# A change to a kernel

A Trainium2 kernel in Tile. Each change is traced through the code before it is run; then its result is given, and at the end why.

## The inputs

From the reference program:

~~~python
D_MODEL = 1024
BATCH = 1
SEQ = 512
DEPTH = 1
HEAD_DIM = 128
HEADS_PER_GROUP = 4
DILATED_GROUPS = ((128, 1), (512, 4), (2048, 16))
N_GROUPS = 3
N_ATTN_HEADS = N_GROUPS * HEADS_PER_GROUP
ATTN_QKV_WIDTH = N_ATTN_HEADS * HEAD_DIM
ATTN_OUT_WIDTH = HEADS_PER_GROUP * HEAD_DIM
BAND_BLOCK = 128
LRU_WIDTH = D_MODEL
LRU_HEADS = 4
LRU_HEAD_DIM = LRU_WIDTH // LRU_HEADS
CONV_WIDTH = 4
LRU_C = 8.0
D_FF = 2816
REL_BUCKETS = 32
REL_MAX_DISTANCE = 2048
NORM_EPS = 1e-6
N_BRANCHES = 2
W_IN_COLS = 3 * ATTN_QKV_WIDTH + 2 * LRU_WIDTH + N_BRANCHES * D_MODEL
kernel_name = "hybrid_dilated_attn_rglru_macaron"
_drawn_inputs = setup_inputs
def setup_inputs(seed: int = 0) -> dict:
    key = jax.random.key(seed)
    ks = jax.random.split(key, 32)
    f32 = jnp.float32
    def w(k, shape, fan_in):
        return jax.random.normal(k, shape, f32) * (fan_in ** -0.5)
    def gain(k):
        return 1.0 + 0.05 * jax.random.normal(k, (DEPTH, D_MODEL), f32)
    a0 = jax.random.uniform(ks[20], (DEPTH, LRU_WIDTH), f32, 0.9, 0.999)
    s = a0 ** (1.0 / LRU_C)
    a_param = jnp.log(s) - jnp.log1p(-s)
    return {
        "x": jax.random.normal(ks[0], (BATCH, SEQ, D_MODEL), f32),
        "ffn1_norm_pre": gain(ks[1]),
        "ffn1_norm_post": gain(ks[2]),
        "ffn1_w_gate": w(ks[3], (DEPTH, D_MODEL, D_FF), D_MODEL),
        "ffn1_w_up": w(ks[4], (DEPTH, D_MODEL, D_FF), D_MODEL),
        "ffn1_w_down": w(ks[5], (DEPTH, D_FF, D_MODEL), D_FF),
        "mix_norm_pre": gain(ks[6]),
        "mix_norm_post": gain(ks[7]),
        "w_in": w(ks[8], (DEPTH, D_MODEL, W_IN_COLS), D_MODEL),
        "rel_bias_table": 0.2 * jax.random.normal(ks[9], (REL_BUCKETS, N_ATTN_HEADS), f32),
        "conv_w": w(ks[10], (DEPTH, CONV_WIDTH, LRU_WIDTH), CONV_WIDTH),
        "conv_b": 0.02 * jax.random.normal(ks[11], (DEPTH, LRU_WIDTH), f32),
        "lru_w_x": w(ks[12], (DEPTH, LRU_HEADS, LRU_HEAD_DIM, LRU_HEAD_DIM), LRU_HEAD_DIM),
        "lru_b_x": 0.02 * jax.random.normal(ks[13], (DEPTH, LRU_HEADS, LRU_HEAD_DIM), f32),
        "lru_w_a": w(ks[14], (DEPTH, LRU_HEADS, LRU_HEAD_DIM, LRU_HEAD_DIM), LRU_HEAD_DIM),
        "lru_b_a": 0.02 * jax.random.normal(ks[15], (DEPTH, LRU_HEADS, LRU_HEAD_DIM), f32),
        "lru_a_param": a_param,
        "w_attn_branch": w(ks[16], (DEPTH, ATTN_OUT_WIDTH, D_MODEL), ATTN_OUT_WIDTH),
        "w_rec_branch": w(ks[17], (DEPTH, LRU_WIDTH, D_MODEL), LRU_WIDTH),
        "w_out": w(ks[18], (DEPTH, D_MODEL, D_MODEL), D_MODEL),
        "ffn2_norm_pre": gain(ks[21]),
        "ffn2_norm_post": gain(ks[22]),
        "ffn2_w_gate": w(ks[23], (DEPTH, D_MODEL, D_FF), D_MODEL),
        "ffn2_w_up": w(ks[24], (DEPTH, D_MODEL, D_FF), D_MODEL),
        "ffn2_w_down": w(ks[25], (DEPTH, D_FF, D_MODEL), D_FF),
    }
def setup_inputs(seed=0):
    import zlib
    import numpy as np
    out = dict(_drawn_inputs(seed))
    spreads = {}
    factors = {'lru_b_x': 8.0, 'lru_b_a': 8.0, 'ffn2_norm_post': 3.566}
    for name, (base, spread) in spreads.items():
        noise = np.random.default_rng([zlib.crc32(name.encode()), seed]).standard_normal(out[name].shape)
        drawn = base * np.exp(spread * noise) if base else spread * noise
        out[name] = __import__('jax').numpy.asarray(drawn.astype(out[name].dtype))
    for name, factor in factors.items():
        out[name] = (out[name] * factor).astype(out[name].dtype)
    return out
~~~

## The kernel

This version passes the check below. Parts that the changes do not touch are left out, as marked.

~~~python
import math
from contextlib import ExitStack
import numpy as np
import concourse.bass as bass
import concourse.tile as tile
from concourse import mybir
from concourse._compat import with_exitstack
F32 = mybir.dt.float32
F32R = mybir.dt.float32r
AF = mybir.ActivationFunctionType
ALU = mybir.AluOpType
AX = mybir.AxisListType
P = 128
T = 512
# ... lines 15 to 21 stand in the diff
HB = 256
RAW_W = 2048
NEG = -1.0e30
AHEAD = 100
EVAC = 200
# ... lines 27 to 41 stand in the diff
            plan.append((("in", 12 + g * 4 + h), 1024))
        plan.append((("in", 24 + h), 1024))
        if h % 2 == 0:
            for g in (1, 2):
                for k4 in range(2):
                    plan.append((("v", g, h // 2, k4), 1024))
    ffn(1)
    del plan[:4]
    for k in range(KC):
        plan.insert(k, (("start", k), 512))
    for h in range(NH):
        qkv(h)
    for c in range(KC):
        plan.append((("in", 52 + c), 1024))
    for m in range(KC):
        plan.append((("attn", m), 512))
    for h in range(NH):
        for c in (2 * h, 2 * h + 1):
            plan.append((("in", 36 + c), 1024))
        for c in (2 * h, 2 * h + 1):
            plan.append((("in", 44 + c), 1024))
        plan.append((("lru", h), 1024))
        for c in GATE1[h]:
            plan.append((("in", 60 + c), 1024))
    for m in range(KC):
        plan.append((("rec", m), 1024))
    for m in range(KC):
        plan.append((("out", m), 1024))
    ffn(2)
    return plan
def stream_groups():
    groups, cur, w = [], [], 0
    for key, width in stream_plan():
        if w + width > RAW_W or (cur and cur[0][0][0] == "start"):
            groups.append(cur)
            cur, w = [], 0
        cur.append((key, w, width))
        w += width
    groups.append(cur)
# ... lines 81 to 83 left out
for _n, _w in (("g1a", 8), ("g1b", 8), ("gma", 8), ("gmb", 8), ("g2a", 8), ("g2b", 8),
               ("cw", 32), ("cb", 8), ("bx", 8), ("ba", 8), ("ap", 8)):
    SMALL[_n] = (_o, _w)
    _o += _w
SMALL_W = _o
CONST_W = 2 * 128 + 4
@with_exitstack
def hybrid_layer(ctx: ExitStack, tc: tile.TileContext, xT: bass.AP, wst: bass.AP, small: bass.AP,
                 consts: bass.AP, bias: bass.AP, out: bass.AP):
# ... lines 93 to 110 stand in the diff
    ident = cst[:, 0:P]
    same = cst[:, P:2 * P]
    msk = cst[:, 2 * P:2 * P + 4]
    DVE.memset(ones, 1.0)
# ... lines 115 to 124 stand in the diff
            w = grp[-1][1] + grp[-1][2]
            raw = wpool.tile([P, RAW_W], F32, name="raw", tag="raw", bufs=2)
            src = bass.AP(tensor=wst.tensor, offset=wst.offset + state["off"], ap=[[w, P], [1, w]])
            nc.sync.dma_start(raw[:, :w], src)
            state["raw"] = raw
            state["off"] += w * P
        k, o, w = grp[i]
        assert k == key, (k, key)
        src = state["raw"][:, o:o + w]
        if i + 1 == len(grp):
# ... lines 135 to 160 stand in the diff
        return wt[:, :n * P].rearrange("p (k c) -> p k c", c=P)
    def split(dh, dl, src):
        ACT.activation(dh, src, AF.Copy)
        DVE.tensor_sub(dl, src, dh.bitcast(F32))
    def acc_ps():
        return psum.tile([P, T], F32, name="acc", tag="acc", bufs=5)
    def aux_ps():
        return psum.tile([P, T], F32, name="aux", tag="aux", bufs=3)
    def tmp(name):
        return tpool.tile([P, T], F32, name=name, tag="t")
    def mm3(ps, wh, wl, xh, xl, first, last):
        PE.matmul(ps, wh, xh, start=first, stop=False)
# ... lines 173 to 193 stand in the diff
    def halves(sl):
        return (sl,) if sl.stop - sl.start == HB else HALVES
    def ntile(name, bufs):
        return npool.tile([P, HB], F32, name=name, tag=name, bufs=bufs)
    def sq_add(acc, src, sl, first, apart=False):
        for s in halves(sl):
            if first:
                ACT.activation(acc[:, s], src(s), AF.Square)
            else:
                q = ntile("sq", 2)
                ACT.activation(q, src(s), AF.Square)
                if apart:
                    return q
                DVE.tensor_add(acc[:, s], acc[:, s], q)
    def rstd(acc, r, sl, extra=None):
        for s in halves(sl):
            ps = aux_ps()[:, :HB]
            PE.matmul(ps, ones, acc[:, s], start=True, stop=extra is None)
            if extra is not None:
                PE.matmul(ps, ones, extra, start=False, stop=True)
            v, y = ntile("v", 2), ntile("y", 2)
            ACT.activation(y, ps, AF.Abs_reciprocal_sqrt, bias=eps, scale=1.0 / D)
            DVE.tensor_scalar(v, ps, 1.0 / D, EPS, op0=ALU.mult, op1=ALU.add)
            DVE.tensor_mul(v, v, y)
            DVE.scalar_tensor_tensor(v, v, -0.5, y, op0=ALU.mult, op1=ALU.mult)
            DVE.scalar_tensor_tensor(r[:, s], v, 1.5, y, op0=ALU.add, op1=ALU.mult)
    def warm(acc):
# ... lines 221 to 241 stand in the diff
        tails = {}
        for m in range(KC - nl):
            ps = acc_ps()
            gemm(ps, fetch(key(m)), x)
            evac(m, ps, FULL)
            sq_add(acc, lambda s: facc[:, m, s], FULL, m == 0)
# ... lines 248 to 254 stand in the diff
                gemm(ps, wts[m - KC + nl], x, sl)
                evac(m, ps, sl)
                last = sq_add(acc, lambda s: facc[:, m, s], sl, m == 0, end and m == KC - 1)
                ACT.activation(facc[:, m, sl], facc[:, m, sl], AF.Copy, scale=gain(gi, m))
                tails[sl.start] = last
                if m == KC - nl and sl.start:
                    rstd(acc, rp, HALVES[0], tails[0])
        for sl in HALVES:
            if sl.start:
                rstd(acc, rp, sl, tails[HB])
            for m in range(KC):
                if m % 2 == 0:
                    residual(rp, m, sl)
                nxt(sl, m)
# ... lines 269 to 314 stand in the diff
    for _ in range(WARM):
        PE.matmul(wu[:, :P], ones, ones, start=True, stop=True)
    wts = fetch_start()
    first = [acc_ps() for _ in range(4)]
    for k in range(KC):
        wh, wl, raw = wts[k]
        pre_norm(u1, "g1a", k, FULL)
# ... lines 322 to 328 stand in the diff
        o, w = SMALL[nm]
        DVE.tensor_scalar(ghalf[:, i * 8:i * 8 + 8], sm[:, o:o + w], 0.5, None, op0=ALU.mult)
    nc.sync.dma_start(cst, consts)
    um = [None]
    r2 = npool.tile([P, T], F32, name="r", tag="r", bufs=2)
# ... lines 334 to 347 stand in the diff
            return ap.rearrange("q (b p r) -> q p b r", b=4, p=4)
        def pbr(ap):
            return ap.rearrange("q (p b r) -> q p b r", p=4, b=4)
        def evac(t, ps, g):
            if g == 0:
                DVE.tensor_mul(nat(t), pbr(ps), pbr(r2))
            else:
                DVE.tensor_mul(t, ps, r2)
        rcol = apool.tile([P, 4], F32, name="rcol")
        vpair = {}
        def values_pair(i):
            for g in (1, 2):
                pss = [acc_ps().rearrange("q (b c) -> q b c", b=2) for _ in range(2)]
                for k4 in range(2):
                    wh, wl = (t.rearrange("p (k c) -> p k c", k=4) for t in fetch(("v", g, i, k4)))
                    for kk in range(4):
                        k = 4 * k4 + kk
                        for b in range(4):
# ... lines 366 to 372 stand in the diff
                    ACT.activation(vpair[g][:, b, :], pss[b // 2][:, b % 2, :], AF.Copy, scale=rcol[:, b:b + 1])
        def qkv(hd, first=None):
            q, k, v, keys = [], [], [], []
            for g in range(NG):
                keys += [("in", g * 4 + hd), ("in", 12 + g * 4 + hd)]
            pss = gemm_first(keys[:4], um) if first else []
            if first:
                pt = aux_ps()
                for b in range(4):
                    PE.transpose(pt[:, b * P:(b + 1) * P], r2[:, b * P:(b + 1) * P], ident)
                ACT.activation(rcol, pt.rearrange("q (b c) -> q b c", b=4)[:, :, 0], AF.Copy)
            for i in range(6):
                if i < len(pss):
# ... lines 386 to 392 stand in the diff
                (q, k)[i % 2].append(t)
            ps = acc_ps()
            gemm(ps, fetch(("in", 24 + hd)), um)
            vn = apool.tile([P, T], F32, name="vn", tag="vn", bufs=1)
            evac(vn, ps, 0)
            pt = aux_ps()
            for b in range(4):
                PE.transpose(pt[:, b * P:(b + 1) * P], vn[:, b * P:(b + 1) * P], ident)
            v0 = apool.tile([P, 4, P], F32, name="v0", tag="v0", bufs=2)
            ACT.activation(v0, pt.rearrange("q (b c) -> q b c", b=4), AF.Copy)
            if hd % 2 == 0:
                values_pair(hd // 2)
            cs = slice(hd % 2 * P, hd % 2 * P + P)
# ... lines 406 to 408 left out
        scale = 1.0 / math.sqrt(P)
        def attend(hd, heads):
            q, k, vt = heads
            bs = apool.tile([P, 512], F32, name="bs", tag="bs", bufs=1)
            nc.sync.dma_start(bs, bias[hd])
            st = apool.tile([P, 2, NG, 4], F32, name="st", tag="st", bufs=2)
            stn = apool.tile([P, 2, 4], F32, name="stn", tag="stn", bufs=2)
            p0 = [facc[:, 0, :], facc[:, 1, :]]
            sp = [aux_ps(), aux_ps()]
            PE.matmul(sp[0][:, 0:128], q[0][:, 0:P], k[0][:, 0:P], start=True, stop=True)
# ... lines 419 to 478 left out
            w0 = apool.tile([P, 4, 1], F32, name="w0", tag="w0", bufs=2)
            exchange(w0, e[:, 0:1, :], 1)
            def transposed(i, blocks):
                ps, o = aux_ps(), 0
                for b in blocks:
                    PE.transpose(ps[:, o:o + P], b, ident)
                    o += P
                t = facc[:, i, :]
                ACT.activation(t[:, :o], ps[:, :o], AF.Copy)
                return t
            pts = []
            for g in (1, 2):
                pv = pg[g - 1]
                DVE.tensor_mul(pv, pv, e[:, g, :, None].to_broadcast([P, 4, P]))
                pts.append(transposed(3 + g, [pv[:, b, :] for b in range(4)]))
            for b in range(4):
                DVE.tensor_scalar(win[b], win[b], w0[:, b, :], None, op0=ALU.mult)
            ta = transposed(6, [p0[0][:, i * P:(i + 1) * P] for i in range(3)])
            tb = transposed(7, [p0[1][:, i * P:(i + 1) * P] for i in range(4)])
            om = aux_ps()
            for g in (1, 2):
                for b in range(4):
                    PE.matmul(om[:, b * P:(b + 1) * P], vt[g][:, b, :], pts[g - 1][:, b * P:(b + 1) * P],
                              start=g == 1 and b == 0, stop=False, skip_group_check=True)
            on = pbr(om)
            for i, (b, j) in enumerate(((0, 0), (1, 0), (1, 1), (2, 1), (2, 2), (3, 2), (3, 3))):
# ... lines 505 to 512 stand in the diff
                qkvs[hd + 1] = qkv(hd + 1)
        apool_cm.__exit__(None, None, None)
        for c in range(KC):
            ps = acc_ps()
            gemm(ps, fetch(("in", 52 + c)), um)
            DVE.tensor_mul(facc[:, c, :], ps, r2)
            ACT.activation(facc[:, c, :], facc[:, c, :], AF.Sigmoid)
        for c in range(KC):
            ps = acc_ps()
            gemm(ps, fetch(("attn", c)), attn)
# ... lines 523 to 529 stand in the diff
        def s8(name):
            return lpool.tile([P, 8], F32, name=name)
        o, w = SMALL["ap"]
        av = sm[:, o:o + w]
        na, ab, ex, zz, z2, po = (s8(n) for n in ("na", "ab", "ex", "zz", "z2", "po"))
        sp4, sp8 = s8("sp4"), s8("sp8")
        DVE.tensor_scalar(na, av, -1.0, None, op0=ALU.mult)
        DVE.tensor_tensor(ab, av, na, op=ALU.min)
        ACT.activation(ex, ab, AF.Exp)
        DVE.tensor_scalar(zz, ex, 2.0, None, op0=ALU.add)
# ... lines 540 to 547 left out
        DVE.tensor_scalar(na, na, 0.0, None, op0=ALU.max)
        DVE.scalar_tensor_tensor(po, po, 2.0, na, op0=ALU.mult, op1=ALU.add)
        DVE.tensor_scalar(sp4, po, 4.0, None, op0=ALU.mult)
        DVE.tensor_scalar(sp8, po, -8.0, None, op0=ALU.mult)
# ... lines 552 to 554 left out
            return ap.rearrange("q (p i) -> q p i", p=4)
        for hd in range(NH):
            xcs, xch, xcl, gel = [], [], [], []
            for j in range(2):
                c = 2 * hd + j
                ps = acc_ps()
                gemm(ps, fetch(("in", 36 + c)), um)
                xr = lpool.tile([P, 3 + T], F32, name="xr", tag="xr", bufs=2)
# ... lines 563 to 569 stand in the diff
                        DVE.scalar_tensor_tensor(xc, xr[:, t:t + T], col("cw", t * 8 + c), xc,
                                                 op0=ALU.mult, op1=ALU.add)
                    split(xh, xl, xc)
                xcs.append(xc)
                xch.append(xh)
                xcl.append(xl)
            for j in range(2):
                c = 2 * hd + j
                ps = acc_ps()
                gemm(ps, fetch(("in", 44 + c)), um)
                ge = lpool.tile([P, T], F32, name="ge", tag="ge", bufs=2)
                with tc.high_priority(offset=EVAC):
                    DVE.tensor_mul(ge, ps, r2)
                ACT.activation(ge, ge, AF.Gelu_apprx_tanh)
                gel.append(ge)
            wh, wl = fetch(("lru", hd))
            a_ = wh.rearrange("p (w i c) -> p w i c", w=2, i=2)
            b_ = wl.rearrange("p (w i c) -> p w i c", w=2, i=2)
            gates = []
            for j in range(2):
                c = 2 * hd + j
                gs = []
                for w, bn in ((1, "ba"), (0, "bx")):
                    ps = aux_ps()
                    for i in range(2):
                        js = slice(j * P, (j + 1) * P)
                        mm3(ps, a_[:, w, i, js], b_[:, w, i, js], xch[i], xcl[i], i == 0, i == 1)
                    g = lpool.tile([P, T], F32, name="gt", tag="gt", bufs=4)
                    ACT.activation(g, ps, AF.Sigmoid, bias=col(bn, c))
                    gs.append(g)
                gates.append(gs)
            for j in range(2):
                c = 2 * hd + j
                ga, gx = gates[j]
                th, r0 = tmp("th"), tmp("r0")
                ACT.activation(th, ga, AF.Tanh, scale=sp4[:, c:c + 1])
                ACT.activation(r0, ga, AF.Exp, scale=sp8[:, c:c + 1])
                ACT.activation(r0, r0, AF.Copy, bias=0.5, scale=0.5)
                DVE.scalar_tensor_tensor(ga, th, 1.0, r0, op0=ALU.add, op1=ALU.mult)
                DVE.scalar_tensor_tensor(r0, ga, 2.0, r0, op0=ALU.subtract, op1=ALU.mult)
                DVE.tensor_mul(ga, th, r0)
                ACT.activation(ga, ga, AF.Copy, bias=1.0, scale=2.0)
                ACT.activation(th, th, AF.Sqrt)
                DVE.scalar_tensor_tensor(th, th, -2.0, r0, op0=ALU.mult, op1=ALU.mult)
                DVE.tensor_mul(gx, gx, xcs[j])
# ... lines 615 to 621 stand in the diff
                with tc.high_priority(offset=EVAC):
# ... lines 623 to 648 stand in the diff
    large = np.minimum(large, 31)
    return np.where(dist < 16, dist, large)
def _bias(table):
    n = np.arange(P)
    off = 4 * (n % 32) + n // 32
    s0 = off[:, None] + P - np.concatenate([off, off + P])[None, :]
    i = np.arange(P)
    s1 = i[:, None] - i[None, :]
# ... lines 657 to 659 left out
    res = np.empty((NH, P, 512), np.float32)
    for hd in range(NH):
        for g, (sl, s, d, m) in enumerate(((slice(0, 256), s0, 1, m0), (slice(256, 384), s1, 4, m1),
                                           (slice(384, 512), s1, 4, m2))):
            vals = table[:, g * 4 + hd][_bucket(np.maximum(s, 0) * d)]
            res[hd, :, sl] = np.where(m, vals, np.float32(NEG))
    return res
def _consts():
    c = np.zeros((P, CONST_W), np.float32)
    c[:, 0:P] = np.eye(P, dtype=np.float32)
    j = np.arange(P)
    c[:, P:2 * P] = j[:, None] % 32 == j[None, :] % 32
    c[j, 2 * P + j // 32] = 1.0
    return c
def _cols(w, c0, n=P):
    return w[:, c0:c0 + n].reshape(-1, P, n).transpose(1, 0, 2)
def _block(key, a):
    kind = key[0]
    if kind in ("gate", "up"):
        return _cols(a[f"ffn{key[1]}_w_{kind}"], key[2] * P)
# ... lines 680 to 685 stand in the diff
        return _cols(a["w_in"][key[3] * 512:(key[3] + 1) * 512], 3072 + key[1] * 512 + key[2] * 256, 256)
    if kind == "start":
        k = key[1]
        rows = slice(k * P, (k + 1) * P)
        return np.stack([a["ffn1_w_" + n][rows, f * P:(f + 1) * P] for f in (0, 1) for n in ("gate", "up")], 1)
    if kind == "lru":
        w = np.stack([a["lru_w_x"][key[1]], a["lru_w_a"][key[1]]])
        return w.reshape(2, 2, P, 256).transpose(2, 0, 1, 3)
    return _cols(a[{"attn": "w_attn_branch", "rec": "w_rec_branch", "out": "w_out"}[kind]], key[1] * P)
def kernel(**inputs):
# ... lines 696 to 698 left out
    x = np.asarray(inputs["x"])[0]
    a = {k: np.asarray(v) for k, v in inputs.items()}
    a = {k: (v if k in ("x", "rel_bias_table") else v[0]) for k, v in a.items()}
    xT = np.ascontiguousarray(x.reshape(P, 4, D).transpose(2, 1, 0).reshape(KC, P, T))
    parts = []
    for grp in stream_groups():
        parts.append(np.concatenate([_block(k, a).reshape(P, w) for k, _, w in grp], axis=1).reshape(-1))
    wst = np.concatenate(parts)
    def cols(v):
        return np.asarray(v).reshape(-1, KC, P).transpose(2, 0, 1).reshape(P, -1)
    small = np.concatenate([cols(a[k]) for k in (
        "ffn1_norm_pre", "ffn1_norm_post", "mix_norm_pre", "mix_norm_post", "ffn2_norm_pre", "ffn2_norm_post",
        "conv_w", "conv_b", "lru_b_x", "lru_b_a", "lru_a_param")], axis=1)
# ... lines 712 to 714 left out
    args = [nc.dram_tensor(n, v.shape, mybir.dt.from_np(v.dtype), kind="ExternalInput").ap()
            for n, v in arrays.items()]
    args.append(nc.dram_tensor("out_0_dram", (KC, P, T), F32, kind="ExternalOutput").ap())
# ... lines 718 to 723 left out
~~~

## The check

Each version is built for the chip and then run in the instruction-level simulator with its race detector on. The run must end, and the outputs must be finite and agree with the reference within bounds. A version can fail by a data race, a semaphore race, a deadlock, NaN or inf, wrong values, a read of memory that it has not written, or a refusal by the build. The simulator fills memory that was never written with NaN and refuses most reads of bytes that still belong to an earlier tile. Tile gives a tile its slot at its first write; tiles of one tag take their slots in the order in which the code first writes them, while other ready work may be reordered; a deadlock over slots is found when the kernel is built.

## Change 1, to the kernel above

~~~diff
--- before.py
+++ after.py
@@ -15,7 +15,8 @@
 D = 1024
 KC = D // P
 NF = 22
-FF_PARTS = ((0, 8), (8, 16), (16, 22))
+FF_PARTS = ((0, 4), (4, 8), (8, 12), (12, 16), (16, 22))
+NSTD = 3
 NG = 3
 NH = 4
 EPS = 1e-6
@@ -27,15 +28,33 @@
 NFIRST = 5
 WARM = 10
 GATE1 = ((), (0, 1), (2, 3), (4, 5, 6, 7))
+def ffn_order():
+    order = [("std", f) for f in range(NSTD)] + [("prep", NSTD)]
+    for a, (f0, f1) in enumerate(FF_PARTS):
+        fs = range(max(f0, NSTD), f1)
+        for i, f in enumerate(fs):
+            if f + 1 < NF:
+                order.append(("prep", f + 1))
+            n = len(fs)
+            ms = range(-(-KC * i // n), -(-KC * (i + 1) // n)) if a else ()
+            order.append(("prod", f, a - 1, tuple(ms)))
+    return order
+def down_width(a):
+    return (FF_PARTS[a][1] - FF_PARTS[a][0]) * P
 def stream_plan():
     plan = []
     def ffn(n):
-        for a, (f0, f1) in enumerate(FF_PARTS):
-            for f in range(f0, f1):
-                plan.append((("gate", n, f), 1024))
-                plan.append((("up", n, f), 1024))
-            for m in range(KC):
-                plan.append((("down", n, a, m), (f1 - f0) * P))
+        for ev in ffn_order():
+            if ev[0] == "std":
+                plan.append((("gate", n, ev[1]), 1024))
+                plan.append((("up", n, ev[1]), 1024))
+            elif ev[0] == "prep":
+                plan.append((("gu", n, ev[1]), 2048))
+            else:
+                for m in ev[3]:
+                    plan.append((("down", n, ev[2], m), down_width(ev[2])))
+        for m in range(KC):
+            plan.append((("down", n, len(FF_PARTS) - 1, m), down_width(len(FF_PARTS) - 1)))
     def qkv(h):
         for g in range(NG):
             plan.append((("in", g * 4 + h), 1024))
@@ -93,18 +112,25 @@
     nc = tc.nc
     DVE, ACT, PE = nc.vector, nc.scalar, nc.tensor
     cpool = ctx.enter_context(tc.tile_pool(name="cpool", bufs=1))
+    bpool = ctx.enter_context(tc.tile_pool(name="bpool", bufs=6))
     wpool = ctx.enter_context(tc.tile_pool(name="wpool", bufs=4))
-    tpool = ctx.enter_context(tc.tile_pool(name="tpool", bufs=5))
+    tpool = ctx.enter_context(tc.tile_pool(name="tpool", bufs=4))
     npool = ctx.enter_context(tc.tile_pool(name="npool", bufs=1))
-    upool = ctx.enter_context(tc.tile_pool(name="upool", bufs=1))
     psum = ctx.enter_context(tc.tile_pool(name="psum", bufs=1, space=bass.MemoryType.PSUM))
+    dpool = ctx.enter_context(tc.tile_pool(name="dpool", bufs=1, space=bass.MemoryType.DRAM))
     sm = cpool.tile([P, SMALL_W], F32, name="sm")
     cst = cpool.tile([P, CONST_W], F32, name="cst")
     ones = cpool.tile([P, P], F32, name="ones")
     eps = cpool.tile([P, 1], F32, name="eps")
-    h = cpool.tile([P, KC, T], F32, name="h")
     facc = cpool.tile([P, KC, T], F32, name="facc")
     ghalf = cpool.tile([P, 16], F32, name="ghalf")
+    hs = {}
+    def new_h():
+        hs["t"] = [bpool.tile([P, 4, T], F32, name="h", tag="b") for _ in range(2)]
+    def hm(m, sl=slice(0, T)):
+        return hs["t"][m // 4][:, m % 4, sl]
+    def hpair(m, sl):
+        return hs["t"][m // 4][:, m % 4:m % 4 + 2, sl]
     def col(name, i):
         o, w = SMALL[name]
         return sm[:, o + i:o + i + 1]
@@ -115,10 +141,7 @@
     DVE.memset(eps, EPS)
     groups = stream_groups()
     state = {"g": 0, "i": 0, "off": 0, "raw": None}
-    def fetch(key, wp=None):
-        with tc.high_priority(offset=AHEAD if wp is None else 0):
-            return fetch_(key, wp)
-    def fetch_(key, wp):
+    def raw_of(key):
         g, i = state["g"], state["i"]
         grp = groups[g]
         if i == 0:
@@ -135,26 +158,34 @@
             state["g"], state["i"] = g + 1, 0
         else:
             state["i"] = i + 1
-        wh, wl = wtile(wp)
-        split(wh[:, :w], wl[:, :w], src)
-        return wh, wl
-    def wtile(wp=None):
-        wp = wp or wpool
-        return wp.tile([P, 1024], F32R, name="wh", tag="wh"), wp.tile([P, 1024], F32R, name="wl", tag="wl")
+        return src
+    def fetch(key, slot=None):
+        with tc.high_priority(offset=AHEAD if slot is None else 0):
+            src = raw_of(key)
+            w = src.shape[-1]
+            t = slot() if slot else w8() if w > 512 else w4()
+            split(t[:, 0, :w], t[:, 1, :w], src)
+            return t[:, 0, :w], t[:, 1, :w]
+    def w8():
+        return wpool.tile([P, 2, 1024], F32R, name="w8", tag="w8", bufs=4)
+    def w4():
+        return wpool.tile([P, 2, 512], F32R, name="w4", tag="w4", bufs=3)
+    def big(shape, dt=F32R):
+        return bpool.tile(shape, dt, name="big", tag="b")
     def fetch_start():
         raws = [wpool.tile([P, RAW_W], F32, name="raw", tag="raw", bufs=2) for _ in range(2)]
         wts = []
         for k in range(KC):
-            nc.sync.dma_start(h[:, k, :], xT[k])
+            nc.sync.dma_start(hm(k), xT[k])
             if k == 0:
                 nc.sync.dma_start(sm, small)
             raw = raws[k // 4][:, (k % 4) * 512:(k % 4) * 512 + 512]
             nc.sync.dma_start(raw, bass.AP(tensor=wst.tensor, offset=wst.offset + k * 512 * P,
                                            ap=[[512, P], [1, 512]]))
             if k % 2 == 0:
-                wt = wtile()
+                wt = w8()
             o = (k % 2) * 512
-            wts.append((wt[0][:, o:o + 512], wt[1][:, o:o + 512], raw))
+            wts.append((wt[:, 0, o:o + 512], wt[:, 1, o:o + 512], raw))
         state["g"], state["off"] = KC, KC * 512 * P
         return wts
     def k128(wt, n=8):
@@ -173,21 +204,24 @@
         PE.matmul(ps, wh, xl, start=False, stop=False)
         PE.matmul(ps, wl, xh, start=False, stop=last)
     class Act:
-        def __init__(self, t, n):
-            self.hi, self.lo, self.n = t[:, :n, :], t[:, n:2 * n, :], n
+        def __init__(self, hi, lo):
+            self.hi, self.lo, self.n = hi, lo, len(hi)
+    def act_big(name):
+        ts = [big([P, 2, 2, T]) for _ in range(4)]
+        return Act([ts[k // 2][:, 0, k % 2, :] for k in range(8)], [ts[k // 2][:, 1, k % 2, :] for k in range(8)])
     def gemm(ps, wt, x, sl=slice(0, T), n=None):
         n = n or x.n
         a, b = k128(wt[0], n), k128(wt[1], n)
         for k in range(n):
-            mm3(ps, a[:, k, :], b[:, k, :], x.hi[:, k, sl], x.lo[:, k, sl], k == 0, k == n - 1)
-    def gemm_first(keys, x, wx=None):
-        wts = [fetch(k, None if i < 4 else wx) for i, k in enumerate(keys)]
+            mm3(ps, a[:, k, :], b[:, k, :], x.hi[k][:, sl], x.lo[k][:, sl], k == 0, k == n - 1)
+    def gemm_first(keys, x, slots=None):
+        wts = [fetch(k, None if i < 4 else slots.pop(0)) for i, k in enumerate(keys)]
         pss = [acc_ps() for _ in keys]
         for sl in HALVES:
             for k in range(x.n):
                 for wt, ps in zip(wts, pss):
-                    mm3(ps[:, sl], k128(wt[0])[:, k, :], k128(wt[1])[:, k, :], x.hi[:, k, sl],
-                        x.lo[:, k, sl], k == 0, k == x.n - 1)
+                    mm3(ps[:, sl], k128(wt[0])[:, k, :], k128(wt[1])[:, k, :], x.hi[k][:, sl],
+                        x.lo[k][:, sl], k == 0, k == x.n - 1)
         return pss
     FULL = slice(0, T)
     HALVES = (slice(0, HB), slice(HB, T))
@@ -221,21 +255,21 @@
         d = cpool.tile([P, 1], F32, name="warm", tag="warm")
         ACT.activation(d, acc[:, 0:1], AF.Abs_reciprocal_sqrt, bias=eps, scale=1.0 / D)
     def pre_norm(x, gname, m, sl):
-        z = h[:, m, sl]
-        ACT.activation(x.hi[:, m, sl], z, AF.Copy, scale=col(gname, m))
-        DVE.scalar_tensor_tensor(x.lo[:, m, sl], z, col(gname, m), x.hi[:, m, sl].bitcast(F32),
+        z = hm(m, sl)
+        ACT.activation(x.hi[m][:, sl], z, AF.Copy, scale=col(gname, m))
+        DVE.scalar_tensor_tensor(x.lo[m][:, sl], z, col(gname, m), x.hi[m][:, sl].bitcast(F32),
                                  op0=ALU.mult, op1=ALU.subtract)
     def pre_rstd(acc, r, sl):
         for m in range(KC):
-            sq_add(acc, lambda s: h[:, m, s], sl, m == 0)
+            sq_add(acc, lambda s: hm(m, s), sl, m == 0)
         rstd(acc, r, sl)
     def gain(gi, m):
         return ghalf[:, gi * 8 + m:gi * 8 + m + 1] if gi is not None else col("gmb", m)
     def residual(rp, m, sl):
-        t = npool.tile([P, 2, HB], F32, name="res", tag="res", bufs=2)
+        t = tpool.tile([P, 2, HB], F32, name="res", tag="t")
         DVE.tensor_mul(t, facc[:, m:m + 2, sl], rp[:, None, sl].to_broadcast([P, 2, HB]))
-        DVE.tensor_add(h[:, m:m + 2, sl], h[:, m:m + 2, sl], t)
-    def last_product(key, x, evac, gi, nxt, then, wx, end=False):
+        DVE.tensor_add(hpair(m, sl), hpair(m, sl), t)
+    def last_product(key, x, evac, gi, nxt, then, slots, end=False):
         acc = npool.tile([P, T], F32, name="acc", tag="acc", bufs=2)
         rp = npool.tile([P, T], F32, name="rp", tag="r", bufs=2)
         nl = 8 if end else 4
@@ -248,7 +282,7 @@
             ACT.activation(facc[:, m, :], facc[:, m, :], AF.Copy, scale=gain(gi, m))
         if nl < 8:
             warm(acc)
-        wts = [fetch(key(m), None if m < 4 else wx) for m in range(KC - nl, KC)]
+        wts = [fetch(key(m), None if m < 4 else slots.pop(0)) for m in range(KC - nl, KC)]
         for sl in HALVES:
             for m in range(KC - nl, KC):
                 ps = acc_ps()[:, :HB]
@@ -269,46 +303,161 @@
         if then:
             for sl in HALVES:
                 then(sl)
-    def ffn(n, x, r, actpool, acttag, first, nxt, then, wx):
-        def act_of(psg, psu, act, j):
+    def x_forms(gname, r, tx):
+        f32 = spool[0]
+        x00, x10 = facc[:, 0:4, 0:HB], facc[:, 4:8, 0:HB]
+        x01, x11 = facc[:, 0:4, HB:T], facc[:, 4:8, HB:T]
+        t = {}
+        def form(name, src, last=False):
+            t[name] = tx.tile([P, 2, 4, HB], F32R, name="tx", tag="tx") if last else big([P, 2, 4, HB])
+            split(t[name][:, 0], t[name][:, 1], src)
+        def scaled():
+            for m in (0, 1, 2, 3, 4, 5, 6, 7):
+                DVE.scalar_tensor_tensor(facc[:, m, :], hm(m), col(gname, m), r, op0=ALU.mult, op1=ALU.mult)
+            form("p1", x00)
+            form("p2", x10)
+        def sums():
+            t1 = f32.tile([P, 4, HB], F32, name="t1", tag="s", bufs=2)
+            DVE.tensor_sub(t1, x00, x01)
+            t2 = f32.tile([P, 4, HB], F32, name="t2", tag="s", bufs=2)
+            DVE.scalar_tensor_tensor(t2, x11, -1.0, t1, op0=ALU.mult, op1=ALU.subtract)
+            form("p6", t2, True)
+            form("p5", t1)
+            DVE.tensor_sub(x01, x11, x01)
+            form("p7", x01)
+            DVE.scalar_tensor_tensor(t2, t2, -1.0, x10, op0=ALU.mult, op1=ALU.subtract)
+            form("p4", t2)
+            form("p3", x11)
+        return t, [scaled, sums]
+    spool = [None]
+    def w_forms(n, f):
+        with tc.high_priority(offset=AHEAD):
+            raw = raw_of(("gu", n, f))
+            u0, u1, g0, g1 = (raw[:, i * 512:(i + 1) * 512] for i in range(4))
+            s12 = spool[0].tile([P, 2, 512], F32, name="s12", tag="s", bufs=2)
+            DVE.tensor_add(s12[:, 1, :], u0, u1)
+            DVE.tensor_add(s12[:, 0, :], s12[:, 1, :], g0)
+            DVE.tensor_add(u0, u0, g0)
+            a, b, c, d = w8(), w8(), w8(), w4()
+            split(a[:, 0, :], a[:, 1, :], raw[:, 1024:2048])
+            DVE.tensor_add(g1, s12[:, 0, :], g1)
+            split(b[:, 0, :], b[:, 1, :], s12.rearrange("p s c -> p (s c)"))
+            split(c[:, 0, :], c[:, 1, :], raw[:, 0:1024])
+            split(d[:, 0, :], d[:, 1, :], g1)
+            lo, hi = slice(0, 512), slice(512, 1024)
+            return {"p1": a[:, :, lo], "p2": a[:, :, hi], "p6": b[:, :, lo], "p5": b[:, :, hi],
+                    "p7": c[:, :, lo], "p4": c[:, :, hi], "p3": d}
+    def ffn(n, x, r, gname, apool, first, nxt, then, slots):
+        tx = apool
+        spool[0] = apool
+        t, steps = x_forms(gname, r, tx)
+        acts = {}
+        def act_at(f):
+            if f // 4 not in acts:
+                at = apool.tile([P, 8, T], F32R, name="act", tag="act", bufs=3)
+                acts[f // 4] = Act([at[:, j, :] for j in range(4)], [at[:, 4 + j, :] for j in range(4)])
+            return acts[f // 4].hi[f % 4], acts[f // 4].lo[f % 4]
+        def part(a):
+            f0, f1 = FF_PARTS[a]
+            his, los = zip(*(act_at(f) for f in range(f0, f1)))
+            return Act(his, los)
+        def std_out(psg, psu, f):
             g, u = tmp("g"), tmp("u")
             DVE.tensor_mul(g, psg, r)
             ACT.activation(g, g, AF.Silu)
             DVE.tensor_mul(u, psu, r)
             DVE.tensor_mul(u, u, g)
-            split(act.hi[:, j, :], act.lo[:, j, :], u)
-        for a, (f0, f1) in enumerate(FF_PARTS):
-            nf = f1 - f0
-            act = Act(actpool.tile([P, 16, T], F32R, name="act", tag=acttag), nf)
-            f = f0
+            split(*act_at(f), u)
+        def product(p, ps, w, start):
+            for k in range(4):
+                ks = slice(k * P, (k + 1) * P)
+                wh, wl, xh, xl = w[p][:, 0, ks], w[p][:, 1, ks], t[p][:, 0, k, :], t[p][:, 1, k, :]
+                PE.matmul(ps, wh, xh, start=start and k == 0, stop=False, skip_group_check=True)
+                PE.matmul(ps, wh, xl, start=False, stop=False, skip_group_check=True)
+                PE.matmul(ps, wl, xh, start=False, stop=k == 3, skip_group_check=True)
+        def down(a, m):
+            ps = acc_ps()
+            gemm(ps, fetch(("down", n, a, m)), part(a))
             if a == 0:
-                keys = [(w, n, i) for i in range(3) for w in ("gate", "up")]
-                pss = first or gemm_first(keys[:NFIRST], x, wx)
-                for j in range(3):
-                    while len(pss) < 2 * j + 2:
-                        pss.append(acc_ps())
-                        gemm(pss[-1], fetch(keys[len(pss) - 1]), x)
-                    act_of(pss[2 * j], pss[2 * j + 1], act, j)
-                f = 3
-            while f < f1:
-                psg, psu = acc_ps(), acc_ps()
-                gemm(psg, fetch(("gate", n, f)), x)
-                gemm(psu, fetch(("up", n, f)), x)
-                act_of(psg, psu, act, f - f0)
-                f += 1
-            if a < 2:
-                for m in range(KC):
-                    ps = acc_ps()
-                    gemm(ps, fetch(("down", n, a, m)), act)
-                    if a == 0:
-                        ACT.activation(facc[:, m, :], ps, AF.Copy)
-                    else:
-                        DVE.tensor_add(facc[:, m, :], ps, facc[:, m, :])
+                ACT.activation(facc[:, m, :], ps, AF.Copy)
             else:
-                def evac(m, ps, sl):
-                    DVE.tensor_add(facc[:, m, sl], ps, facc[:, m, sl])
-                last_product(lambda m: ("down", n, a, m), act, evac, n - 1, nxt, then, wx, n == 2)
-    u1 = Act(upool.tile([P, 16, T], F32R, name="u1", tag="u"), 8)
+                DVE.tensor_add(facc[:, m, :], ps, facc[:, m, :])
+        def copy(ps):
+            c = tpool.tile([P, HB], F32, name="c", tag="c", bufs=6)
+            with tc.high_priority(offset=EVAC):
+                ACT.activation(c, ps, AF.Copy)
+            return c
+        def sum_of(dst, ps, c):
+            with tc.high_priority(offset=EVAC):
+                DVE.tensor_add(dst, ps, c)
+        def prod(f, w, a, ms):
+            ms = list(ms)
+            b, y, z = acc_ps()[:, :HB], acc_ps()[:, :HB], aux_ps()[:, :HB]
+            g, u = tmp("g"), tmp("u")
+            product("p1", b, w, True)
+            c1 = copy(b)
+            product("p2", y, w, True)
+            sum_of(g[:, :HB], y, c1)
+            if ms:
+                down(a, ms.pop(0))
+            product("p6", b, w, False)
+            c6 = copy(b)
+            product("p5", z, w, True)
+            c5 = copy(z)
+            product("p7", b, w, False)
+            c7 = copy(b)
+            with tc.high_priority(offset=EVAC):
+                DVE.tensor_add(u[:, HB:], c7, c5)
+            if ms:
+                down(a, ms.pop(0))
+            product("p4", y, w, True)
+            sum_of(u[:, :HB], y, c7)
+            product("p3", z, w, False)
+            sum_of(g[:, HB:], z, c6)
+            for m in ms:
+                down(a, m)
+            ACT.activation(g, g, AF.Silu)
+            DVE.scalar_tensor_tensor(u, g, -1.0, u, op0=ALU.mult, op1=ALU.mult)
+            split(*act_at(f), u)
+        keys = [(w, n, i) for i in range(NSTD) for w in ("gate", "up")]
+        pss = first or gemm_first(keys[:NFIRST], x, slots)
+        forms = {}
+        for ev in ffn_order():
+            if ev[0] == "std":
+                j = ev[1]
+                while len(pss) < 2 * j + 2:
+                    pss.append(acc_ps())
+                    gemm(pss[-1], fetch(keys[len(pss) - 1]), x)
+                std_out(pss[2 * j], pss[2 * j + 1], j)
+                if j < 2:
+                    steps[j]()
+            elif ev[0] == "prep":
+                forms[ev[1]] = w_forms(n, ev[1])
+            else:
+                prod(ev[1], forms.pop(ev[1]), ev[2], ev[3])
+        def evac(m, ps, sl):
+            DVE.tensor_add(facc[:, m, sl], ps, facc[:, m, sl])
+        a = len(FF_PARTS) - 1
+        return lambda: last_product(lambda m: ("down", n, a, m), part(a), evac, n - 1, nxt, then, slots, n == 2)
+    def act_two(pool):
+        ts = [pool.tile([P, 8, T], F32R, name="act", tag="act", bufs=3) for _ in range(2)]
+        return Act([ts[0][:, k, :] for k in range(8)], [ts[1][:, k, :] for k in range(8)])
+    def spare(pool):
+        def pair():
+            t = pool.tile([P, 8, T], F32R, name="act", tag="act", bufs=3)
+            return [t[:, 4 * i:4 * i + 4, :].rearrange("p (s k) t -> p s (k t)", s=2) for i in range(2)]
+        def one():
+            return pool.tile([P, 2, 4, HB], F32R, name="tx", tag="tx").rearrange("p s k t -> p s (k t)")
+        both = []
+        def of_pair():
+            if not both:
+                both.extend(pair())
+            return both.pop(0)
+        return [of_pair, of_pair, one, w8]
+    ff1 = ExitStack()
+    ap1 = ff1.enter_context(tc.tile_pool(name="act1", bufs=1))
+    new_h()
+    u1 = act_two(ap1)
     acc = npool.tile([P, T], F32, name="acc", tag="acc", bufs=2)
     warm(eps)
     wu = aux_ps()
@@ -322,7 +471,7 @@
         split(wh, wl, raw)
         for j in range(4):
             js = slice(j * P, (j + 1) * P)
-            mm3(first[j], wh[:, js], wl[:, js], u1.hi[:, k, :], u1.lo[:, k, :], k == 0, k == KC - 1)
+            mm3(first[j], wh[:, js], wl[:, js], u1.hi[k], u1.lo[k], k == 0, k == KC - 1)
     r1 = npool.tile([P, T], F32, name="r", tag="r", bufs=2)
     pre_rstd(acc, r1, FULL)
     for i, nm in enumerate(("g1b", "g2b")):
@@ -334,14 +483,19 @@
     acc2 = npool.tile([P, T], F32, name="acc", tag="acc", bufs=2)
     def to_mixer(sl, m):
         if um[0] is None:
-            um[0] = Act(upool.tile([P, 16, T], F32R, name="um", tag="u"), 8)
+            um[0] = act_big("um")
         pre_norm(um[0], "gma", m, sl)
-    with tc.tile_pool(name="act1", bufs=1) as ap1, tc.tile_pool(name="wx1", bufs=4) as wx:
-        ffn(1, u1, r1, ap1, "act1", first, to_mixer, lambda sl: pre_rstd(acc2, r2, sl), wx)
+    end1 = ffn(1, u1, r1, "g1a", ap1, first, to_mixer, lambda sl: pre_rstd(acc2, r2, sl), spare(ap1))
+    new_h()
+    for m in range(KC):
+        nc.gpsimd.dma_start(hm(m), xT[m])
+    end1()
+    ff1.close()
     um = um[0]
     with ExitStack() as mx:
         tpl = mx.enter_context(tc.tile_pool(name="attn_out", bufs=1))
-        attn = Act(tpl.tile([P, 8, T], F32R, name="attn"), 4)
+        attn_t = tpl.tile([P, 8, T], F32R, name="attn")
+        attn = Act([attn_t[:, i, :] for i in range(4)], [attn_t[:, 4 + i, :] for i in range(4)])
         apool_cm = tc.tile_pool(name="attention", bufs=1)
         apool = apool_cm.__enter__()
         def nat(ap):
@@ -366,7 +520,7 @@
                             bl = slice(b * P, (b + 1) * P)
                             o = pss[b // 2][:, b % 2, :]
                             for t, (x, w) in enumerate(((um.hi, wh), (um.hi, wl), (um.lo, wh))):
-                                PE.matmul(o, x[:, k, bl], w[:, kk, :], start=k == 0 and t == 0 and b % 2 == 0,
+                                PE.matmul(o, x[k][:, bl], w[:, kk, :], start=k == 0 and t == 0 and b % 2 == 0,
                                           stop=k == KC - 1 and t == 2, skip_group_check=True)
                 vpair[g] = apool.tile([P, 4, 256], F32, name="vp", tag=f"vp{g}", bufs=1)
                 for b in range(4):
@@ -386,7 +540,7 @@
                     ps = pss[i]
                 else:
                     ps = acc_ps()
-                    gemm(ps, fetch(keys[i], apool if first and i == 4 else None), um)
+                    gemm(ps, fetch(keys[i]), um)
                 nm = "qk"[i % 2]
                 t = apool.tile([P, T], F32, name=nm, tag=nm, bufs=6)
                 evac(t, ps, i // 2)
@@ -505,8 +659,8 @@
                 t = (ta if i < 3 else tb)[:, (i % 3 if i < 3 else i - 3) * P:][:, :P]
                 PE.matmul(on[:, :, b, :], vt[0][:, j, :], t.rearrange("q (p r) -> q p r", p=4),
                           start=False, stop=i == 6, skip_group_check=True)
-            ACT.activation(attn.hi[:, hd, :], om, AF.Copy)
-            DVE.tensor_sub(attn.lo[:, hd, :], om, attn.hi[:, hd, :].bitcast(F32))
+            ACT.activation(attn.hi[hd], om, AF.Copy)
+            DVE.tensor_sub(attn.lo[hd], om, attn.hi[hd].bitcast(F32))
         for hd in range(NH):
             attend(hd, qkvs.pop(hd))
             if hd + 1 < NH:
@@ -523,7 +677,8 @@
             DVE.tensor_mul(facc[:, c, :], ps, facc[:, c, :])
     with ExitStack() as mx:
         rpool = mx.enter_context(tc.tile_pool(name="rec", bufs=1))
-        rec = Act(rpool.tile([P, 16, T], F32R, name="rec"), 8)
+        rec_t = rpool.tile([P, 16, T], F32R, name="rec")
+        rec = Act([rec_t[:, i, :] for i in range(8)], [rec_t[:, 8 + i, :] for i in range(8)])
         sig = rpool.tile([P, KC, T], F32, name="sig")
         lpool_cm = tc.tile_pool(name="lru", bufs=1)
         lpool = lpool_cm.__enter__()
@@ -563,7 +718,7 @@
                 DVE.memset(xr[:, 0:3], 0.0)
                 with tc.high_priority(offset=EVAC):
                     DVE.tensor_mul(ip(xr[:, 3:]), pi(ps), pi(r2))
-                xc, xh, xl = sig[:, c, :], rec.hi[:, c, :], rec.lo[:, c, :]
+                xc, xh, xl = sig[:, c, :], rec.hi[c], rec.lo[c]
                 with tc.high_priority(offset=EVAC):
                     ACT.activation(xc, xr[:, 3:], AF.Identity, bias=col("cb", c), scale=col("cw", 3 * 8 + c))
                     for t in (2, 1, 0):
@@ -615,7 +770,7 @@
                 DVE.tensor_mul(gx, gx, th)
                 DVE.tensor_tensor_scan(th, ga, gx, 0.0, op0=ALU.mult, op1=ALU.add)
                 DVE.tensor_mul(pi(gel[j]), ip(th), pi(gel[j]))
-                split(rec.hi[:, c, :], rec.lo[:, c, :], gel[j])
+                split(rec.hi[c], rec.lo[c], gel[j])
             for c in GATE1[hd]:
                 ps = acc_ps()
                 gemm(ps, fetch(("in", 60 + c)), um)
@@ -623,26 +778,35 @@
                     DVE.tensor_mul(sig[:, c, :], ps, r2)
                 ACT.activation(sig[:, c, :], sig[:, c, :], AF.Sigmoid)
         lpool_cm.__exit__(None, None, None)
-        mg = Act(upool.tile([P, 16, T], F32R, name="mg", tag="u"), 8)
+        mg = act_big("mg")
         for c in range(KC):
             ps = acc_ps()
             gemm(ps, fetch(("rec", c)), rec)
             DVE.tensor_mul(sig[:, c, :], ps, sig[:, c, :])
             DVE.tensor_add(sig[:, c, :], sig[:, c, :], facc[:, c, :])
-            split(mg.hi[:, c, :], mg.lo[:, c, :], sig[:, c, :])
-    u2pool = ctx.enter_context(tc.tile_pool(name="u2pool", bufs=1))
-    u2 = Act(u2pool.tile([P, 16, T], F32R, name="u2"), 8)
+            split(mg.hi[c], mg.lo[c], sig[:, c, :])
+    ap2 = ctx.enter_context(tc.tile_pool(name="act2", bufs=1))
+    u2 = act_two(ap2)
     r3 = npool.tile([P, T], F32, name="r", tag="r", bufs=2)
     acc3 = npool.tile([P, T], F32, name="acc", tag="acc", bufs=2)
-    wx = ctx.enter_context(tc.tile_pool(name="wx2", bufs=4))
     def evac(m, ps, sl):
         ACT.activation(facc[:, m, sl], ps, AF.Copy)
     def to_ffn2(sl, m):
         pre_norm(u2, "g2a", m, sl)
-    last_product(lambda m: ("out", m), mg, evac, None, to_ffn2, lambda sl: pre_rstd(acc3, r3, sl), wx)
+    slots = spare(ap2)
+    last_product(lambda m: ("out", m), mg, evac, None, to_ffn2, lambda sl: pre_rstd(acc3, r3, sl), slots)
+    kept = dpool.tile([2, P, 4 * T], F32, name="kept")
+    for i in range(2):
+        nc.gpsimd.dma_start(kept[i], hs["t"][i].rearrange("p k t -> p (k t)"))
     def to_out(sl, m):
-        nc.sync.dma_start(out[m][:, sl], h[:, m, sl])
-    ffn(2, u2, r3, upool, "u", None, to_out, None, wx)
+        nc.sync.dma_start(out[m][:, sl], hm(m, sl))
+    def wide():
+        return big([P, 2, 1024])
+    end2 = ffn(2, u2, r3, "g2a", ap2, None, to_out, None, [spare(ap2)[2]] + [wide] * 4)
+    new_h()
+    for i in range(2):
+        nc.gpsimd.dma_start(hs["t"][i].rearrange("p k t -> p (k t)"), kept[i])
+    end2()
 def _bucket(dist):
     nf = np.maximum(dist, 1).astype(np.float32)
     large = 16 + (np.log(nf / np.float32(16.0)) / np.float32(math.log(2048 / 16)) * np.float32(16)).astype(np.int32)
@@ -680,6 +844,9 @@
     if kind == "down":
         f0, f1 = FF_PARTS[key[2]]
         return _cols(a[f"ffn{key[1]}_w_down"][f0 * P:f1 * P], key[3] * P)
+    if kind == "gu":
+        u, g = (_cols(a[f"ffn{key[1]}_w_{k}"], key[2] * P) for k in ("up", "gate"))
+        return np.concatenate([u, g], axis=1)
     if kind == "in":
         return _cols(a["w_in"], key[1] * P)
     if kind == "v":
~~~

### Trace

1. The diff, hunk by hunk.
- `FF_PARTS` goes to five parts; `NSTD = 3` is new.
- `ffn_order` and `down_width` are new. `stream_plan` emits `gu` blocks of width 2048.
- Pools: `bpool` (tag `b`, 6 slots), `dpool` in DRAM, tpool 5 to 4. `upool` and the fixed `h` go. `hm`/`hpair` view two tiles.
- `fetch` splits into `raw_of` plus one `[P,2,w]` tile: `w8` (4 slots) or `w4` (3).
- `Act` holds lists. `gemm`, `gemm_first`, `pre_norm` and `residual` follow; the residual temporary moves to tag `t`.
- `x_forms`, `w_forms`, `product` and `prod` are new: seven products of half size.
- FFN 1 reloads x, FFN 2 saves h to `kept` and reloads it.
- Attention, recurrence and output take list indices; attention's private weight slot goes.
- `_block` gains `gu`.

2. Is the seven-product algebra right? The raw block is u0,u1,g0,g1, since `_block` concatenates up, then gate. The weight forms are p1 g0, p2 g1, p5 S1=u0+u1, p6 S2=S1+g0, p7 u0+g0, p4 u1, p3 S2+g1. The x forms are p1 x00, p2 x10, p5 x00-x01, p6 -x11-x00+x01, p7 x11-x01, p4 x11+x00-x01-x10, p3 x11.
- `g[:HB]` = p1+p2 = g0x00+g1x10, which is the gate.
- Expanding c6 = p1+p6 gives g0(x01-x11) + S1(x01-x00-x11). Adding p5 leaves g0(x01-x11) - S1x11. Adding p3 = (S1+g0+g1)x11 gives g0x01+g1x11, the gate's right half.
- c7 = c6+p7 = S1(x01-x00-x11) + u0(x11-x01). Adding c5 gives -S1x11+u0x11-u0x01 = -u0x01-u1x11, minus up.
- c7+p4 = u0(-x00)+u1(-x10), minus up.

The closing line `scalar_tensor_tensor(u, g, -1.0, u, ...)` restores the sign. r and the gain are already in `facc` through `scaled`.

3. Do in-place writes overtake readers? `u0` changes after `s12[:, 1]` read it. `g1` changes after `split(a...)` read raw 1024:2048, and c and d are split afterwards. In `sums`, `form("p6", t2, True)` precedes the rewrite of t2, and x01 is overwritten after t1 used it. These overlaps lie on tracked tiles, so the traced order is kept.

4. PSUM. `b` starts at p1, is read into c1, continues with p6 (c6), then p7 (c7). Only p1 at k=0 has start=True. That clears the bank's bits and sets those of 256 columns, so later start=False matmuls add, as the Trainium skill's page on PSUM says. `y` is restarted for p4 after `sum_of` read p2. `z` runs p5, then p3 with start=False, giving p5+p3 as needed. b, y and z own separate banks; 5 acc + 3 aux = 8 banks.

5. Stream order. Part 0: std 0..2, prep 3, prep 4, prod 3 with no downs. Part 1, i=0: prep 5, prod 4, downs 0,1. Part 4 has six trips with downs {0,1},{2},{3},{4,5},{6},{7}. `prod` pops m in that same order, and both sides use `ffn_order`. `del plan[:4]` removes gate/up 0 and 1, and FFN 1 resumes at `keys[4]`. Final downs are 768 wide, so `w8` where no slot is given, with n=6. The keys match the assert.

6. Slots of tag `b`. FFN 1: h takes 2, p1,p2,p5,p7 fill 6; p4 and p3 wait for the h tiles, whose last reader is `scaled`. After the last prod, new h (2) and um (4) make 6. Mixer: mg (4) replaces um. FFN 2: p1,p2,p5,p7 replace mg, then p4,p3 wait for h, read by `scaled` and the save into `kept`. At the end new h (2) plus four `wide` make 6. No tile waits on a later one.

7. Tag `act`, 3 slots: u1 uses two, group 0 the third. Group 1 (f=4) waits for the std matmuls; group 3 (f=12) waits for down(0), finished by f=7; group 5 (f=20) follows down(2), finished by f=15. The spare pair takes group 3's slot after down(3). `tx` passes from spare weight to p6 in FFN 2 and, for FFN 1, from p6 to a spare.

8. Can the weight tags lock? Forms of f hold three `w8`; those of f+1 need three more of four. a' fits. b' waits for p1,p2; c' waits for p6,p5. Tag `w4` orders d' before the first down weight, but d' needs only g1, ready after split(a'), not c'. The scheduler may pass blocked c', so down 0 gets the third `w4`, and down 1 gets what down 0 frees. Raw: gu' in one slot, the down group in the other. It holds if blocked work can be passed, which is the stated rule.

9. Are reloaded bytes right? FFN 1's h is unmodified x, so `xT[m]` restores it before `end1()`. FFN 2's `kept[i]` is written after the residuals and read into new tiles as a tracked DRAM tile. Partition layouts match on both copies.

10. Space, FFN phase, bytes per partition: cpool 448+1040+512+4+16384+64+4=18456; bpool 49152; wpool 16384+32768+12288=61440; tpool 8192+6144=14336; npool 4096+4096+6144=14336; act pool 49152+8192+8192=65536. The sum is 223256 before padding. The active partition is 229376, so 6120 remain. The Trainium skill's SBUF page puts the usable space near 208 KiB (212992) after a 16 KiB descriptor carveout; under that the sum is 10264 over. Lines 712 to 714, left out just before the tensors are declared on `nc`, may fix the carveout. The recurrence phase is similar: about 157720+49152+16400 plus small tiles, about 223300. This stays the open risk.

11. Operands: GpSimd only issues same-dtype copies between DRAM and SBUF. The `[P,2,HB]` residual fits tag `t`'s 2 KiB. The `attn` block is 512 wide and fits `w4` with n=4. `gemm_first` in attention has four keys, so `slots.pop` on None is never reached.

12. Weighing: algebra, stream order, slot counts and bank use close on printed lines. The riskiest access is the reuse of bank `b` across p1, p6 and p7, closed by `start=start and k == 0`. The one serious threat is a build refusal over space, decided by an unprinted carveout; the physical partition holds the sum. The forecast is a pass, with that refusal as the main alternative.

Verdict before the run: it passes the check (chance of passing: 62 in 100).

### Result

The version passed the check. It also gave the right result on a Trainium2 chip.

## Why change 1 passed

A near version deadlocked:

~~~text
DeadlockException: Deadlock detected!
Tile raw_588 (needed by I-589, InstDMACopy from kernel.py::151) is waiting for a slot of tag 'raw' (without tag= or offset=, a tile's tag is its name) of pool 'wpool' (bufs=2); all of that tag's slots are held by raw_445, raw_464.
Tile t2_360 (needed by I-361, InstTensorScalarPtr from kernel.py::323) is waiting for a slot of tag 's' of pool 'act1' (bufs=1); all of that tag's slots are held by t1_358.
If the tiles on a line above must be live at the same time, raise bufs= for their tag or give some of them another tag.
  line 885, in kernel: with _tile.TileContext(nc) as tc:
~~~

From that version to this one:

~~~diff
--- before.py
+++ after.py
@@ -318,7 +318,7 @@
             form("p2", x10)
         def sums():
-            t1 = f32.tile([P, 4, HB], F32, name="t1", tag="s")
+            t1 = f32.tile([P, 4, HB], F32, name="t1", tag="s", bufs=2)
             DVE.tensor_sub(t1, x00, x01)
-            t2 = f32.tile([P, 4, HB], F32, name="t2", tag="s")
+            t2 = f32.tile([P, 4, HB], F32, name="t2", tag="s", bufs=2)
             DVE.scalar_tensor_tensor(t2, x11, -1.0, t1, op0=ALU.mult, op1=ALU.subtract)
             form("p6", t2, True)
@@ -335,5 +335,5 @@
             raw = raw_of(("gu", n, f))
             u0, u1, g0, g1 = (raw[:, i * 512:(i + 1) * 512] for i in range(4))
-            s12 = spool[0].tile([P, 2, 512], F32, name="s12", tag="s")
+            s12 = spool[0].tile([P, 2, 512], F32, name="s12", tag="s", bufs=2)
             DVE.tensor_add(s12[:, 1, :], u0, u1)
             DVE.tensor_add(s12[:, 0, :], s12[:, 1, :], g0)
~~~

The place most easily broken is tag `s` in `sums`. `t1` is written first, then `DVE.scalar_tensor_tensor(t2, x11, -1.0, t1, ...)` makes the first write of `t2` while reading `t1`, and `form("p5", t1)` reads `t1` again afterwards. So `t1` cannot be released before `t2` has a slot. `t1`, `t2` and `s12` all carry `tag="s", bufs=2`, which gives `t2` the second slot.

The near version differs only in lacking `bufs=2` on those three lines, so the pool's `bufs=1` applied. The message says so: `t2_360` waits for tag `s` of pool `act1`, held by `t1_358`. The write that waits for the slot is itself a reader of `t1`, so `t1` cannot be released before it runs and no order helps.

The `raw_588` line is likely the result: `s12`, first written later in tag `s`, cannot start, so the raw blocks it reads stay held by `raw_445` and `raw_464`. The message does not name that link.

The deciding rule, that a tile takes a slot at its first write and keeps it until its last access, comes from Tile's slot handling and the message. The near version gave no program, so nothing reached a chip. The passing version ran correctly on Trainium2.

The trace in hindsight. The forecast was right, but no step decided the case the near version exposes. Steps 6 to 8 count slots for tags `b`, `act`, `w8`, `w4` and raw. Tag `s` enters only as 8192 bytes in step 10, so two slots were counted for space and never for liveness. Step 3 orders `t1` and `t2` but not their slots.

Step 10, false: "157720+49152+16400". Two `xr` of 2060 bytes, two `ge` and four `gt` of 2048 make 16408. Its total, "about 223300", is also low: the eight printed `s8` tiles of 32 bytes add 256, which gives at least 223536. Its FFN sum, 223256, recounts correctly.

Step 10 rested on the left-out lines 712 to 714, and step 8 on "if blocked work can be passed". The build settles both for this kernel: the space suffices and the weight tags do not lock. The chip run supports the reuse of bank `b` in step 4.

To carry over. When a change adds temporaries that share a tag in a one-buffer pool, check for each one whether its first write reads an earlier tile of that tag, or precedes that tile's last read, and that the tag's `bufs` covers all tiles then live.
